# A change to a kernel

A Trainium2 kernel in raw Bass. Each change is traced through the code before it is run; then its result is given, and at the end why.

## The inputs

From the reference program:

~~~python
D_MODEL = 1024
BATCH = 1
SEQ = 256
DEPTH = 2
GRID_W = 64
CTX_LEN = 256
BLOCK = 128
EPS = 1e-6
ROPE_THETA = 10000.0
A_HEADS = 8
A_KV_HEADS = 2
A_HEAD_DIM = 128
A_Q = A_HEADS * A_HEAD_DIM
A_KV = A_KV_HEADS * A_HEAD_DIM
B_WIDTH = 512
B_CONV = 31
EVEN_IN = A_Q + 2 * A_KV + 2 * B_WIDTH
EVEN_OUT = A_Q + B_WIDTH
C_HEADS = 16
C_KV_HEADS = 2
C_HEAD_DIM = 64
C_WINDOW = 128
C_Q = C_HEADS * C_HEAD_DIM
C_KV = C_KV_HEADS * C_HEAD_DIM
D_INNER = 1024
D_HEAD_DIM = 64
D_HEADS = D_INNER // D_HEAD_DIM
D_STATE = 128
D_GROUPS = 2
D_CONV = 5
D_CHUNK = 128
D_XBC = D_INNER + 2 * D_GROUPS * D_STATE
ODD_CTX_LO = C_Q
ODD_CTX_HI = C_Q + 2 * C_KV + D_XBC + 2 * D_HEADS
ODD_IN = ODD_CTX_HI + D_INNER
ODD_OUT = C_Q + D_INNER
FFN_HIDDEN = -(-8 * D_MODEL // (3 * 256)) * 256
kernel_name = 'hybrid_prefix_diffusion_trunk'
~~~

The reference program's inputs, by name, type and shape:

~~~text
x: float32 [1, 256, 1024]
c: float32 [1, 1024]
ctx: float32 [1, 256, 1024]
c_ctx: float32 [1024]
mod_w: float32 [2, 1024, 6144]
mod_b: float32 [2, 6144]
norm1_g: float32 [2, 1024]
norm2_g: float32 [2, 1024]
ffn_w_in: float32 [2, 1024, 5632]
ffn_w_out: float32 [2, 2816, 1024]
ev_w_in: float32 [1, 1024, 2560]
ev_w_out: float32 [1, 1536, 1024]
ev_q_g: float32 [1, 128]
ev_k_g: float32 [1, 128]
ev_dw_w: float32 [1, 31, 512]
ev_dw_b: float32 [1, 512]
ev_cn_g: float32 [1, 512]
ev_cn_b: float32 [1, 512]
od_w_in: float32 [1, 1024, 3872]
od_w_out: float32 [1, 2048, 1024]
od_q_g: float32 [1, 64]
od_k_g: float32 [1, 64]
od_sink: float32 [1, 16]
od_conv_w: float32 [1, 5, 1536]
od_conv_b: float32 [1, 1536]
od_dt_bias: float32 [1, 2, 16]
od_A_log: float32 [1, 2, 16]
od_D: float32 [1, 16]
od_gnorm_g: float32 [1, 1024]
~~~

## The kernel

This version passes the check below. Parts that the changes do not touch are left out, as marked.

~~~python
import math
from contextlib import ExitStack
import numpy as np
import concourse.bass as bass
# ... lines 5 to 10 stand in the diff
P = 128
D = 1024
KD = D // P
LAT = 256
CTX = 256
T = LAT + CTX
TT = T // P
LT = LAT // P
# ... lines 19 to 25 left out
C_HEADS, C_HD, C_WINDOW = 16, 64, 128
# ... lines 27 to 91 left out
DWB, CNG, CNB, CVB, GNG, CVEC, AQG, AKG, CQG, CKG, CVW = 128, 132, 136, 140, 152, 160, 176, 177, 178, 179, 180
DWW = 240
VEC_N = 364
SH1, SC1, G1, SH2, SC2, G2 = 0, 8, 16, 24, 32, 40
class Chain:
    def __init__(self, eng, sem):
        self.eng, self.sem, self.n = eng, sem, 0
    def mark(self, ins):
        ins.then_inc(self.sem, 1)
        self.n += 1
        return self.n
    def need(self, count):
        self.eng.wait_ge(self.sem, count)
# ... lines 105 to 108 left out
def build_trunk(nc, a, out):
    with ExitStack() as ctx:
        def sem(name):
            return ctx.enter_context(nc.semaphore(name))
        def psum(name, shape):
            return ctx.enter_context(nc.psum_tensor(name, shape, F32))
# ... lines 115 to 118 left out
        def region(size):
            start = place[0]
            place[0] += (size + 31) // 32 * 32
            assert place[0] <= base + room, (place[0], base + room)
            return start
        def view(name, shape, offset, dtype=F32):
            return nc.alloc_sbuf_tensor_at(name, [P] + list(shape), dtype, offset=offset)
        r_x, r_h, r_big = region(KD * T * 4), region(2 * KD * T * 4), region(2 * 12 * T * 4)
        r_raw, r_split = region(RAW_SLOTS * 8192), region(4 * 8192)
        r_const, r_misc = region(CONST_N * 4), region(29632)
        X = view("X", [KD, T], r_x)
        Hhi = view("Hhi", [KD, T], r_h, F32R)
        Hlo = view("Hlo", [KD, T], r_h + KD * T * 4, F32R)
        hid_hi = view("hid_hi", [12, T], r_big, F32R)
        hid_lo = view("hid_lo", [12, T], r_big + 12 * T * 4, F32R)
        mixC_hi = view("mixC_hi", [16, LAT], r_big, F32R)
        mixC_lo = view("mixC_lo", [16, LAT], r_big + 16 * LAT * 4, F32R)
# ... lines 136 to 139 left out
        modc = view("modc", [512], region(2048))
        vec = view("vec", [VEC_N], region(VEC_N * 4))
        cvec = view("cvec", [KD, 32], region(1024))
        mod = view("mod", [DEPTH, 48, 2], region(768))
# ... lines 144 to 150 stand in the diff
        assert VEC_N == DWW + B_CONV * BT
        xin = view("xin", [TT, D], r_h)
        vrow = view("vrow", [3, P], r_big)
        x_rms = view("x_rms", [KD, T], r_h + KD * T * 4)
# ... lines 155 to 166 left out
        V = view("V", [TT, A_KV * A_HD], r_big + 8 * T * 4)
        Y = view("Y", [BT, T], r_big + 20 * T * 4)
        prob = view("prob", [3, T], r_h)
# ... lines 170 to 176 left out
        Q = view("Q", [KD, LAT], r_misc)
        Kc = view("Kc", [T], r_misc + 8192)
        K2 = view("K2", [2, T], r_misc + 10240)
        Vc = view("Vc", [TT, 2 * C_HD], r_misc + 14336)
# ... lines 181 to 184 left out
        dts = view("dts", [8, TT * 32], r_misc + 24576)
# ... lines 186 to 188 left out
        XC = view("XC", [10, T], r_xc)
        Cc = view("Cc", [S_GROUPS, LAT], r_xc + 10 * T * 4)
        HF = view("HF", [2, KD, T], r_h)
        XS = [HF[:, t // 2, 4 * (t % 2):4 * (t % 2) + 4, LAT:T] for t in range(TT)]
        XDT = [[HF[:, c, 4 * d:4 * d + 4, 0:LAT] for d in range(2)] for c in range(LT)]
        state = view("state", [4, 2, 512], r_big)
        Btok = view("Btok", [TT, S_GROUPS * S_STATE], r_big + 12288)
        XW = view("XW", [2, S_INNER], r_big + 16384)
# ... lines 197 to 204 stand in the diff
        CB = X[:, :, LAT:LAT + P]
        sqQ = [X[:, 2 * i:2 * i + 2, LAT:T] for i in range(2)]
        sqK = X[:, 4:6, LAT:T]
# ... lines 208 to 215 stand in the diff
        def cst(name, lo=0, hi=None, p0=0, p1=P):
            s, n = CONST_COLS[name]
            return const[p0:p1, s + lo:s + (n if hi is None else hi)]
# ... lines 219 to 228 stand in the diff
            if name not in S:
                S[name] = sem(name)
            return S[name]
        raw_loaded = [s(f"raw_loaded{i}") for i in range(RAW_SLOTS)]
# ... lines 233 to 244 left out
        C_Q = C_HEADS * C_HD
        C_X = C_Q + 4 * C_HD
# ... lines 247 to 261 left out
        NW = lambda: sum(i[0] == "w" for i in stream)
# ... lines 263 to 275 left out
        C_OUT = NW()
# ... lines 277 to 313 left out
        def _(sp):
            for t in range(0, TT, LT):
                src = (a["x"] if t < LT else a["ctx"])[0]
                sp.dma_start(xin[:, t:t + LT, :], src.rearrange("(t p) d -> p t d", p=P)).then_inc(s("x_loaded"), 16)
# ... lines 318 to 381 left out
            sp.wait_ge(s("out_stored"), 16 * 2 * LT)
        def splitters(eng, kind):
            def split(w, it=None):
                r = w_raw[w]
                kt, cols = (8, BC) if it is not None else (stream[r][3], stream[r][5])
                n = kt * cols
                if kind == "hi":
                    eng.wait_ge(raw_loaded[r % RAW_SLOTS], at(16 * (r // RAW_SLOTS + 1), it, 16))
                    if w >= 2:
                        eng.wait_ge(block_done, at(w - 1, it, 4))
                    nc.scalar.activation(w_hi[:, w % 2, 0:n], raw[:, r % RAW_SLOTS, 0:n], ACT.Copy).then_inc(hi_split, 1)
                else:
                    eng.wait_ge(hi_split, at(w + 1, it, 4))
                    nc.vector.tensor_tensor(w_lo[:, w % 2, 0:n], raw[:, r % RAW_SLOTS, 0:n],
                                            w_hi[:, w % 2, 0:n].bitcast(F32), ALU.subtract).then_inc(lo_split, 1)
# ... lines 397 to 442 left out
        def _(pool):
            step = Chain(pool, s("pool_step"))
            nc.gpsimd.memset(U[:, :, :, :], 0.0).then_inc(s("pads_A"), 1)
            def norm_lo(n, t):
                for f in range(KD):
# ... lines 448 to 452 left out
                    nc.gpsimd.tensor_tensor(Hlo[:, f, 0:t], n_h[:, f % 4, 0:t], Hhi[:, f, 0:t].bitcast(F32),
                                            ALU.subtract).then_inc(s("h_lo"), 1)
# ... lines 455 to 489 left out
            pool.wait_ge(block_done, C_OUT)
# ... lines 491 to 506 left out
        def _(act):
            step = Chain(act, s("act_step"))
            split = splitters(act, "hi")
# ... lines 510 to 517 left out
            def square(n, f, t, updates=0):
# ... lines 519 to 522 left out
                A(n_sq[:, f % 2, 0:t], X[:, f, 0:t], ACT.Square).then_inc(s("sq_ready"), 1)
            for f in range(1, KD, 2):
                act.wait_ge(s("xT_done"), f + 1)
                A(X[:, f, :], acc[:, f % 4, :], ACT.Copy).then_inc(s("xT_act"), 1)
# ... lines 527 to 535 left out
            def norm(n, t, block):
                root(n, t)
                split(block)
                for f in range(KD):
                    act.wait_ge(s("h_ready"), KD * n + f + 1)
                    A(Hhi[:, f, 0:t], n_h[:, f % 4, 0:t], ACT.Copy).then_inc(s("h_hi"), 1)
            root(0, T)
            split(0)
            for f in range(KD):
                act.wait_ge(s("h_ready"), f + 1)
                A(Hhi[:, f, :], n_h[:, f % 4, :], ACT.Copy).then_inc(s("h_hi"), 1)
            nk = 0
            for n, (kind, _, _) in enumerate(blocksA):
# ... lines 549 to 552 left out
                if kind == "g":
                    A(sgate[:, 2 * n:2 * n + 2, :], acc[:, lo:lo + 2, :], ACT.Sigmoid).then_inc(read_act, 1)
                if kind in ("k", "q"):
# ... lines 556 to 561 left out
                    A(QK[:, 2 * nk:2 * nk + 2, :], acc[:, lo:lo + 2, :], ACT.Copy,
                      scale=vec[:, g0:g0 + 1]).then_inc(read_act, 1)
# ... lines 564 to 570 left out
            A(qsc[:, :, :], p5[:, 0:64].rearrange("p (t h) -> p t h", t=TT), ACT.Sqrt, scale=1.0 / A_HD,
              bias=epsc[:, 0:1]).then_inc(s("qsc_root"), 1)
            def attention(layer, units, O_hi, tile_units, pr, prT, nk_of, qcol, at_end, sink=None, between=None):
                n0 = layer * 32
                def out_hi(tile):
                    act.wait_ge(s("pv_done"), n0 + tile_units * (tile + 1))
                    w = tile_units * P if layer == 0 else LAT
                    A(O_hi[:, tile, 0:w], po[tile % 2][:, 0:w], ACT.Copy).then_inc(s("o_hi"), 1)
                def exp(u):
                    n = n0 + u
                    act.wait_ge(s("nb_ready"), n + 1)
                    if u >= 3:
                        act.wait_ge(s("pT_done"), n - 2)
                    c0, nkt = nk_of(u)
                    A(pr[:, u % 3, c0 * P:T], sbank[u % 3][:, c0 * P:T], ACT.Exp, scale=qcol(u),
                      bias=sm[:, u % 3, 1:2], accum_out=sm[:, u % 3, 2:3]).then_inc(s("exp_done"), 1)
                    if sink is not None:
                        A(sm[:, u % 3, 3:4], sink(u), ACT.Exp, bias=sm[:, u % 3, 1:2]).then_inc(s("sink_done"), 1)
                exp(0)
                for u in range(units):
                    if u + 1 < units:
                        exp(u + 1)
                    copy_T(u, n0 + u, nk_of, prT)
                    if u % tile_units == 1 and u > tile_units:
                        out_hi(u // tile_units - 1)
                    if between is not None:
                        between(u)
                at_end()
                out_hi(units // tile_units - 1)
            def copy_T(u, n, nk_of, prT):
# ... lines 601 to 604 left out
                A(prT[:, u % 2, 0:w], acc[:, 2 + u % 2, 0:w], ACT.Copy).then_inc(s("pT_copied"), 1)
# ... lines 606 to 611 left out
            def conv_activation():
                split(A_OUT + 1)
                act.wait_ge(s("var_mm"), BT)
                A(l_rt[:, :], pmod[:, :], ACT.Sqrt, scale=1.0 / B_WIDTH, bias=epsc[:, 0:1]).then_inc(s("lrt_ready"), 1)
                for n, i in enumerate(CONV_ORDER):
# ... lines 617 to 620 left out
                    step(A(yz[:, i % 2, :], yc[:, i, :], ACT.Silu, scale=vec[:, CNG + i:CNG + i + 1],
                           bias=vec[:, CNB + i:CNB + i + 1]))
                    A(hid_hi[:, 8 + i, :], yz[:, i % 2, :], ACT.Copy).then_inc(s("mixA_hi"), 1)
# ... lines 624 to 637 left out
            def ffn(l, t):
                w = FF[l][1]
                for half, nt in enumerate(HALF):
                    def gate(w, q, it, pair, per):
# ... lines 642 to 644 left out
                        A(f_gate[:, :, 0:t], acc[:, 0:2, 0:t], ACT.Silu).then_inc(read_act, 1)
                    def up(w, q, it, pair, per, hcol):
                        split(w + q + 2, it)
                        act.wait_ge(read_dve, at(FFN_READS[l][2 * half]["dve"] + pair + 1, it, per))
                        A(hcol, f_h[:, :, 0:t], ACT.Copy).then_inc(s("hid_hi_done"), 1)
# ... lines 650 to 655 left out
                    if nt % 4:
                        p_ = nt // 2 - 1
# ... lines 658 to 679 left out
            def xs_copy(k):
                act.wait_ge(s("xsT_done"), k + 1)
                A(xs_half(k), XS_BANK[k][:, :].rearrange("p (b n) -> p b n", b=2), ACT.Copy).then_inc(s("xs_act"), 1)
            for n, (kind, _, _) in enumerate(blocksC):
# ... lines 684 to 686 left out
                if n == 4:
# ... lines 688 to 691 left out
                    A(dts[:, 2, 0:32], ALOG, ACT.Exp).then_inc(s("spexp_ready"), 1)
# ... lines 693 to 704 left out
                if kind == "x":
# ... lines 706 to 716 left out
                    else:
                        A(XB[:, 10:12, 0, 2:2 + LAT], acc[:, lo:lo + 2, 0:LAT], ACT.Copy).then_inc(read_act, 1)
                elif kind == "dt":
                    A(dtT[0:32, :], acc[0:32, lo, :], ACT.Copy).then_inc(read_act, 1)
                elif kind == "kv":
                    step(A(sqK, acc[:, lo, :].rearrange("p (s t) -> p s t", s=2), ACT.Square))
                    step(A(Kc[:, :], acc[:, lo, :], ACT.Copy, scale=vec[:, CKG:CKG + 1]))
                    A(vT[:, :], acc[:, lo + 1, :], ACT.Copy).then_inc(read_act, 1)
                elif kind == "q":
# ... lines 726 to 730 left out
                    if nq == 0:
# ... lines 732 to 735 left out
                        A(Vc[:, :, :], pmod[:, :].rearrange("p (t n) -> p t n", t=TT), ACT.Copy).then_inc(s("v_ready"), 1)
# ... lines 737 to 742 left out
                elif kind == "z":
                    f = 2 * (n - 12)
                    A(Z[:, f:f + 2, :], acc[:, lo:lo + 2, 0:LAT], ACT.Silu).then_inc(read_act, 1)
            for k in range(4):
                act.wait_ge(s("xw_used"), (2, 2, 5, 5)[k])
                A(state[:, k // 2 * 2, k % 2, :], stbank[k // 2 * 4 + k % 2], ACT.Copy).then_inc(s("state_act"), 1)
            act.wait_ge(s("xw_used"), 6)
            def square_y(b):
                for f in (2 * b, 2 * b + 1):
# ... lines 752 to 754 left out
                    A(ysq[:, f % 2, :], XC[:, f, 0:LAT], ACT.Square).then_inc(s("ysq_ready"), 1)
            for k in range(16):
                act.wait_ge(s("seg_ready"), k + 1)
                A(seg[:, k % 4, :], seg[:, k % 4, :], ACT.Exp).then_inc(s("decay_ready"), 1)
                if k >= 4:
                    act.wait_ge(s("inter_mm"), k - 3)
                A(Cd[:, k % 4, :], RB[k % 3][:, :], ACT.Exp).then_inc(s("cexp_ready"), 1)
                if k % 4 == 1 and k > 4:
                    square_y(k // 4 - 1)
            square_y(3)
            act.wait_ge(s("qsc_copied"), 1)
# ... lines 766 to 779 stand in the diff
            act.wait_ge(s("oT_done1"), 4 * LT)
            A(otile[:, 1, 512:1024], OUT_BANK[1][1][:, :], ACT.Copy).then_inc(s("out_ready1"), 1)
        @block.vector
        def _(dve):
            step = Chain(dve, s("dve_step"))
            split = splitters(dve, "lo")
# ... lines 786 to 789 left out
            V_.tensor_copy(vec[:, :], p7[:, 0:VEC_N]).then_inc(s("vec_ready"), 1)
            for f in range(0, KD, 2):
                dve.wait_ge(s("xT_done"), f + 1)
                V_.tensor_copy(X[:, f, :], acc[:, f % 4, :]).then_inc(s("xT_dve"), 1)
            GROUPS = [(l, j) for l in range(DEPTH) for j in range(3)]
            def mod_copy(n):
                dve.wait_ge(mod_used, KD * (n + 1))
                V_.tensor_copy(modc[:, :], pmod[:, :]).then_inc(s("modc_ready"), 1)
            def mod_final(n):
                l, j = GROUPS[n]
                dve.wait_ge(s("modT_done"), n + 1)
                for v in range(2):
                    src = pmod[:, :].rearrange("p (b g c) -> p g b c", b=4, g=4)[:, :, :, v]
                    b0 = MODB + 48 * l + 16 * j
                    step(V_.tensor_tensor(mod[:, l, 16 * j:16 * j + 16, v].rearrange("p (g b) -> p g b", g=4), src,
                                          vec[:, b0:b0 + 16].rearrange("p (g b) -> p g b", g=4), ALU.add))
                norm_of = {0: (2 * l, SC1, N1G), 2: (2 * l + 1, SC2, N2G)}.get(j)
                if norm_of:
                    k, sc, g0 = norm_of
                    for v in range(2):
                        step(V_.scalar_tensor_tensor(out=gain[:, k, :, v], in0=mod[:, l, sc:sc + KD, v], scalar=1.0,
                                                     in1=vec[:, g0 + KD * l:g0 + KD * (l + 1)], op0=ALU.add,
                                                     op1=ALU.mult))
                V_.memset(ysum[:, 0:1], 0.0).then_inc(s("mod_ready"), 1)
            def scaled(f, t, o):
                return V_.tensor_tensor(o, X[:, f, 0:t], p6[:, 0:t], ALU.mult)
            def inverse_root(n, t):
                used = 32 * (t // P)
                dve.wait_ge(s("rt_ready"), n + 1)
                V_.reciprocal(n_rs[0:used, :], n_rt[0:used, :]).then_inc(s("rs_ready"), 1)
# ... lines 820 to 849 left out
            for f in range(2, KD + 2, 2):
# ... lines 851 to 854 left out
                V_.tensor_tensor(Hlo[:, f - 1, :], n_h[:, (f - 1) % 4, :], Hhi[:, f - 1, :].bitcast(F32),
                                 ALU.subtract).then_inc(s("h_lo_dve"), 1)
            def rope(out2, rot, tmp, cos, sin):
                step(V_.tensor_tensor(tmp, rot, sin, ALU.mult))
                step(V_.tensor_tensor(out2, out2, cos, ALU.mult))
                V_.tensor_tensor(out2, out2, tmp, ALU.add).then_inc(s("rope_done"), 1)
# ... lines 861 to 922 left out
            V_.tensor_copy(qrow[0:16, :], p7[0:16, :]).then_inc(s("qrow_ready"), 1)
# ... lines 924 to 929 left out
            V_.tensor_scalar(qsc[:, :, :], qsc[:, :, :], A_HD ** -0.5, None, ALU.mult).then_inc(s("qsc_ready"), 1)
            dve.wait_ge(s("qsc_ready"), 1)
            mod_final(1)
            def attention(layer, O_hi, O_lo, pr, nk_of, qcol, at_end, sink=None, between=None):
                n0 = 32 * layer
                def softmax_step(v, u):
                    if v is not None:
                        dve.wait_ge(s("s_done"), n0 + v + 1)
                        top = step.mark(V_.reduce_max(sm[:, v % 3, 0:1], sbank[v % 3][:, nk_of(v)[0] * P:T], AX.X))
                    if u is not None:
                        dve.wait_ge(s("exp_done"), n0 + u + 1)
                        total = sm[:, u % 3, 2:3]
                        if sink is not None:
                            dve.wait_ge(s("sink_done"), u + 1)
                            total = sm[:, u % 3, 6:7]
                            summed = step.mark(V_.tensor_tensor(total, sm[:, u % 3, 2:3], sm[:, u % 3, 3:4], ALU.add))
                    if v is not None and sink is not None:
                        step.need(top)
                        top = step.mark(V_.tensor_scalar(sm[:, v % 3, 5:6], sm[:, v % 3, 0:1], qcol(v), sink(v), ALU.mult,
                                                         ALU.max))
                    if u is not None:
                        if sink is not None:
                            step.need(summed)
                        inverse = step.mark(V_.reciprocal(sm[:, u % 3, 4:5], total))
                    if v is not None:
                        step.need(top)
                        if sink is not None:
                            ins = V_.tensor_scalar(sm[:, v % 3, 1:2], sm[:, v % 3, 5:6], -1.0, None, ALU.mult)
                        else:
                            ins = V_.tensor_scalar(sm[:, v % 3, 1:2], sm[:, v % 3, 0:1], qcol(v), -1.0, ALU.mult, ALU.mult)
                        ins.then_inc(s("nb_ready"), 1)
                    if u is not None:
                        step.need(inverse)
                        p_ = pr[:, u % 3, nk_of(u)[0] * P:T]
                        V_.tensor_scalar(p_, p_, sm[:, u % 3, 4:5], None, ALU.mult).then_inc(s("p_norm"), 1)
                def out_lo(tile):
                    dve.wait_ge(s("o_hi"), 8 * layer + tile + 1)
                    w = T if layer == 0 else LAT
                    V_.tensor_tensor(O_lo[:, tile, 0:w], po[tile % 2][:, 0:w], O_hi[:, tile, 0:w].bitcast(F32),
                                     ALU.subtract).then_inc(s("o_lo"), 1)
                softmax_step(0, None)
                softmax_step(1, None)
# ... lines 972 to 981 stand in the diff
                        out_lo(u // 4 - 1)
                    if between is not None:
                        between(u)
                at_end()
                out_lo(7)
            def conv_centre(u):
                for i in {21: (0, 1), 22: (2, 3)}.get(u, ()):
                    dve.wait_ge(s("mu_mm"), 1)
                    V_.scalar_tensor_tensor(out=yc[:, i, :], in0=pmod[:, :], scalar=-1.0 / B_WIDTH, in1=Y[:, i, :],
                                            op0=ALU.mult, op1=ALU.add).then_inc(s("yc_ready"), 1)
            def conv_norm():
                split(A_OUT + 1)
                dve.wait_ge(s("lrt_ready"), 1)
                step(V_.reciprocal(l_rt[:, :], l_rt[:, :]))
                for i in CONV_ORDER:
                    V_.tensor_tensor(yc[:, i, :], yc[:, i, :], l_rt[:, :], ALU.mult).then_inc(s("yn_ready"), 1)
                for n, i in enumerate(CONV_ORDER):
                    dve.wait_ge(s("mixA_hi"), n + 1)
                    V_.tensor_tensor(hid_lo[:, 8 + i, :], yz[:, i % 2, :], hid_hi[:, 8 + i, :].bitcast(F32),
                                     ALU.subtract).then_inc(s("mixA_lo"), 1)
            attention(0, hid_hi, hid_lo, prob, lambda u: (0, 4) if u % 4 < 2 else (2, 2),
                      lambda u: qsc[:, u % 4, u // 4:u // 4 + 1], conv_norm, between=conv_centre)
            def update(l, g0, pair, m, t, it=None):
                for i in range(2):
                    for v in range(t // LAT):
                        cols = slice(v * LAT, (v + 1) * LAT)
                        if it is None:
                            xs, gt = X[:, m + i, cols], mod[:, l, g0 + m + i, v:v + 1]
                        else:
                            xs = X[:, bass.ds(it * 4 + (m + i), 1), cols].rearrange("p a t -> p (a t)")
                            gt = mod[:, l, bass.ds(it * 4 + (g0 + m + i), 1), v:v + 1].rearrange("p a v -> p (a v)")
                        ins = V_.scalar_tensor_tensor(out=xs, in0=acc[:, 2 * pair + i, cols], scalar=gt, in1=xs,
                                                      op0=ALU.mult, op1=ALU.add)
                ins.then_inc(read_dve, 1)
            def out_projection(w, l, t, first=0):
                for n, (pair, _) in enumerate(OUT_ORDER[l]):
                    if n >= first:
                        split(w + n + 1)
                    if n in (2, 3, 5, 7):
                        dve.wait_ge(block_done, w + n + 1)
                        update(l, G1, pair % 2, 2 * pair, t)
# ... lines 1023 to 1028 stand in the diff
                for half, nt in enumerate(HALF):
                    R = FFN_READS[l][2 * half]
                    def up(w, q, it, pair, per, hi, lo):
                        split(w + q + 1, it)
                        dve.wait_ge(block_done, at(w + q + 1, it, 4))
                        dve.wait_ge(read_act, at(R["act"] + pair + 1, it, per))
                        V_.tensor_tensor(f_h[:, :, 0:t], acc[:, 2:4, 0:t], f_gate[:, :, 0:t], ALU.mult)\
                            .then_inc(read_dve, 1)
                        split(w + q + 2, it)
                        dve.wait_ge(s("hid_hi_done"), at(hid + pair + 1, it, per))
                        V_.tensor_tensor(lo, f_h[:, :, 0:t], hi.bitcast(F32), ALU.subtract).then_inc(s("hid_lo_done"), 1)
                        dve.wait_ge(s("hid_lo_done"), at(hid + pair + 1, it, per))
                    n_in = nt // 4
                    with dve.Fori(0, n_in) as it:
                        for p_ in range(2):
                            cols = bass.ds(it * 4 + 2 * p_, 2)
                            up(w, 2 * p_ + 1, it, p_, 2, hid_hi[:, cols, 0:t], hid_lo[:, cols, 0:t])
                    w += 4 * n_in
                    if nt % 4:
                        p_ = nt // 2 - 1
# ... lines 1049 to 1058 left out
                    else:
                        for q in range(8):
# ... lines 1061 to 1065 left out
                            if l == 1 and q == 6:
                                dve.wait_ge(s("oT_done0"), 4 * LT)
# ... lines 1068 to 1114 left out
            for n, (kind, _, _) in enumerate(blocksC):
                split(w + n + 1)
                if n == 13:
                    dve.wait_ge(s("aux_done"), 10)
                    V_.tensor_copy(qrowC, p7[0:16, 0:LAT]).then_inc(s("qrow_ready"), 1)
# ... lines 1120 to 1138 left out
                if n == 3:
                    dve.wait_ge(s("dtT_done"), 1)
                    dve.wait_ge(s("rows_loaded"), 64)
                    V_.tensor_tensor(dts[:, 0, :].rearrange("p (t h) -> p t h", t=TT),
                                     p7[:, 0:TT * 32].rearrange("p (t h) -> p t h", t=TT),
                                     DTB.unsqueeze(1).to_broadcast([P, TT, 32]), ALU.add).then_inc(s("dt_ready"), 1)
# ... lines 1145 to 1221 left out
            def gate_y(b):
                dve.wait_ge(s("intra_mm"), 4 * b + 4)
                dve.wait_ge(s("inter_mm"), 4 * b + 4)
                for i in range(2):
                    f = 2 * b + i
                    y = XC[:, f, 0:LAT]
                    step(V_.scalar_tensor_tensor(out=y, in0=y, scalar=Dcol[:, f:f + 1],
                                                 in1=acc[:, b, i * LAT:(i + 1) * LAT], op0=ALU.mult, op1=ALU.add))
# ... lines 1230 to 1232 left out
            for k in range(16):
# ... lines 1234 to 1236 left out
                sv = heads4(seg[:, k % 4, :])
                V_.tensor_tensor(sv, sv, CB[:, 4 * d + 2 * c + b // 2, :].unsqueeze(1).to_broadcast([P, 4, P]), ALU.mult)\
# ... lines 1239 to 1243 left out
                    segments(k + 2)
                if k % 4 == 0 and k:
                    gate_y(k // 4 - 1)
            gate_y(3)
# ... lines 1248 to 1272 stand in the diff
            ffn(1, LAT)
            dve.wait_ge(s("oT_done1"), 4 * LT)
            V_.tensor_copy(otile[:, 0, 512:1024], OUT_BANK[1][0][:, :]).then_inc(s("out_ready0"), 1)
        @block.tensor
        def _(pe):
            mm = nc.tensor.matmul
            ident = cst("ident")
            def T_(o, x, n=P):
                return nc.tensor.transpose(o, x, cst("ident", 0, n, 0, n))
            pe.wait_ge(s("const_loaded"), 16)
            pe.wait_ge(s("small_loaded"), 16 * (len(VECTORS) + 4))
            T_(p7[:, 0:128], vrow[:, 0, :])
            T_(p7[:, 128:240], vrow[0:112, 1, :], 112)
            T_(p7[:, 240:364], vrow[0:124, 2, :], 124).then_inc(s("vec_T"), 1)
            pe.wait_ge(s("x_loaded"), 32)
            for f in range(KD):
                if f >= 4:
                    pe.wait_ge(s("xT_act") if f % 2 else s("xT_dve"), (f - 4) // 2 + 1)
                for t in range(TT):
                    ins = T_(acc[:, f % 4, t * P:(t + 1) * P], xin[:, t, f * P:(f + 1) * P])
                ins.then_inc(s("xT_done"), 1)
            def mod_unit(m):
                n, k = m // KD, m % KD
                r = m_raw[m]
                pe.wait_ge(raw_loaded[r % RAW_SLOTS], 16 * (r // RAW_SLOTS + 1))
                if m == 0:
                    pe.wait_ge(s("cvec_ready"), 1)
                if k == 0 and n:
                    pe.wait_ge(s("mod_ready"), n)
                if k == 0 and n == 4:
                    pe.wait_ge(s("yrt_ready"), 1)
                for g in range(4):
                    ins = mm(pmod[32 * g:32 * g + 32, :], cvec[:, k, :], raw[:, r % RAW_SLOTS, g * 512:(g + 1) * 512],
                             start=(k == 0), stop=(k == KD - 1))
                ins.then_inc(mod_used, 1)
            def mod_T(n):
                pe.wait_ge(s("modc_ready"), n + 1)
                for b in range(4):
                    ins = T_(pmod[:, b * P:(b + 1) * P], modc[:, b * P:(b + 1) * P])
                ins.then_inc(s("modT_done"), 1)
# ... lines 1313 to 1405 left out
            def conv_sums(u):
# ... lines 1407 to 1413 left out
                for i in {23: (0, 1), 25: (2, 3)}.get(u, ()):
                    pe.wait_ge(s("yc_ready"), BT)
                    pe.wait_ge(s("yq_ready"), i + 1)
                    mm(pmod[:, :], cst("ones"), yq[:, i % 2, :], start=(i == 0), stop=(i == BT - 1)).then_inc(s("var_mm"), 1)
            def attention(layer, nk_of, scores, value, pr, prT, out_of):
                n0 = 32 * layer
                def S_(u):
                    if u >= 3:
                        pe.wait_ge(s("exp_done"), n0 + u - 2)
                    scores(u).then_inc(s("s_done"), 1)
                def turn(u):
                    pe.wait_ge(s("p_norm"), n0 + u + 1)
                    if u >= 2:
                        pe.wait_ge(s("pT_copied"), n0 + u - 1)
                    c0, nkt = nk_of(u)
                    for j in range(nkt):
                        ins = T_(acc[:, 2 + u % 2, j * P:(j + 1) * P], pr[:, u % 3, (c0 + j) * P:(c0 + j + 1) * P])
                    ins.then_inc(s("pT_done"), 1)
                def pv(u):
                    pe.wait_ge(s("pT_copied"), n0 + u + 1)
                    tile = u // 4
                    if u % 4 == 0 and tile >= 2:
                        pe.wait_ge(s("o_lo"), 8 * layer + tile - 1)
                    c0, nkt = nk_of(u)
                    for j in range(nkt):
                        ins = mm(out_of(u), value(u, c0 + j), prT[:, u % 2, j * P:(j + 1) * P], start=(j == 0),
                                 stop=(j == nkt - 1))
                    ins.then_inc(s("pv_done"), 1)
                S_(0)
                S_(1)
# ... lines 1444 to 1456 stand in the diff
                pv(31)
            def scoresA(u):
                h, t = u // 4, u % 4
                cols = slice(0, T) if t < LT else slice(LAT, T)
                return mm(sbank[u % 3][:, cols], QK[:, A_KV + h, t * P:(t + 1) * P], QK[:, h // 4, cols], start=True,
# ... lines 1462 to 1468 left out
            def out_block(l, n):
                w, kt, hi, lo, t, reads0, waits, norm = OUT[l]
                pair, part = OUT_ORDER[l][n]
                for sem_, count in waits.get(n, ()):
                    pe.wait_ge(sem_, count)
                if n in (4, 6):
                    pe.wait_ge(read_dve, reads0 + pair - 1)
                pe.wait_ge(lo_split, w + n + 1)
                w_h, w_l = split_block(w + n, kt)
                second = n in (2, 3, 5, 7)
                product([acc[:, 2 * (pair % 2) + m, 0:t] for m in range(2)], w_h, w_l,
                        lambda j: (hi[:, kt * part + j, 0:t], lo[:, kt * part + j, 0:t]), kt,
                        first=not second, last=second).then_inc(block_done, 1)
                square_sums(norm, n, t)
            OUT = ((A_OUT, 6, hid_hi, hid_lo, T, after_A_in["dve"],
# ... lines 1484 to 1490 stand in the diff
                      lambda u: po[(u // 4) % 2][:, (u % 4) * P:(u % 4 + 1) * P])
            for n in range(1, 8):
                out_block(0, n)
            def out_turn(half):
                for b in range(4):
# ... lines 1496 to 1498 left out
                    for c in range(LT):
                        T_(OUT_BANK[half][c][:, b * P:(b + 1) * P], X[:, f, c * P:(c + 1) * P])\
                            .then_inc(s(f"oT_done{half}"), 1)
            def ffn(l, t):
                w = FF[l][1]
                hid = sum(HALF) // 2 * l
                for half, nt in enumerate(HALF):
# ... lines 1506 to 1551 left out
            def auxC(m):
                if m == 0:
                    pe.wait_ge(read_act, C_READS[7][1])
                    mm(p5[:, :], cst("pair"), sqK, start=True, stop=True)
                    mm(p6[:, 0:LAT], cst("rotC"), Kc[:, 0:LAT], start=True, stop=True).then_inc(s("aux_done"), 1)
# ... lines 1557 to 1667 left out
            def decays(k):
# ... lines 1669 to 1671 left out
                mm(RB[k % 3][:, :], cst("ones"), rx[:, k % 4, :], start=True, stop=True).then_inc(s("R_mm"), 1)
# ... lines 1673 to 1682 left out
            for k in range(16):
# ... lines 1684 to 1690 left out
                for h in range(4):
                    ins = mm(outs[h], XDT[c][d][:, b, h * S_HD:(h + 1) * S_HD], seg[:, k % 4, h * P:(h + 1) * P],
                             start=(k % 4 == 0 and h < 2), stop=False, skip_group_check=True)
# ... lines 1694 to 1698 left out
                for h in range(4):
                    hh = 4 * (b % 2) + h
                    ins = mm(outs[h], state[:, st, b // 2, hh * S_HD:(hh + 1) * S_HD], Cd[:, k % 4, h * P:(h + 1) * P],
                             start=False, stop=(k % 4 == 3), skip_group_check=True)
                ins.then_inc(s("inter_mm"), 1)
                if k + 3 < 16:
                    decays(k + 3)
                if k % 4 == 2 and k > 4:
                    sum_y(k // 4 - 1)
            sum_y(3)
# ... lines 1709 to 1725 stand in the diff
            out_turn(1)
SEG = [(b, c, d) for b in range(4) for c, d in ((0, 0), (1, 0), (1, 1), (0, 1))]
SEG_STATE = {(0, 0): 0, (1, 0): 1, (1, 1): 2, (0, 1): 3}
XS_TILES = (2, 3, 0, 1)
# ... lines 1730 to 1735 left out
    (("after", 0, 0),), (("before", 1, 1),),
]
POOL_TAPS = 21
CONV_DVE = (BT - 1) * B_CONV - (B_CONV - POOL_TAPS) + 1
# ... lines 1740 to 1748 stand in the diff
def kernel(**inputs):
    import concourse.bacc as bacc
    from concourse.bass_utils import run_bass_kernel_spmd
    nc = bacc.Bacc("TRN2", target_bir_lowering=False, num_devices=1)
# ... lines 1753 to 1761 left out
~~~

## The check

Each version is built for the chip and then run in the instruction-level simulator with its race detector on. The run must end, and the outputs must be finite and agree with the reference within bounds. A version can fail by a data race, a semaphore race, a deadlock, NaN or inf, wrong values, a read of memory that it has not written, or a refusal by the build. The simulator fills memory that was never written with NaN and refuses most reads of bytes that still belong to an earlier tile.

## Change 1, to the kernel above

~~~diff
--- before.py
+++ after.py
@@ -5,6 +5,7 @@
 from concourse import mybir
 F32 = mybir.dt.float32
 F32R = mybir.dt.float32r
+BF16 = mybir.dt.bfloat16
 ALU = mybir.AluOpType
 ACT = mybir.ActivationFunctionType
 AX = mybir.AxisListType
@@ -144,7 +145,10 @@
         gain = view("gain", [4, KD, 2], region(256))
         rows = view("rows", [96], region(384))
         qsc = view("qsc", [TT, 16], region(256))
-        sm = view("sm", [3, 8], region(96))
+        r_sm = region(192)
+        sm, smC = view("sm", [3, 8], r_sm), view("smC", [3, 8, 2], r_sm)
+        identB = view("identB", [P], region(256), BF16)
+        maskB = view("maskB", [2, P], region(512), BF16)
         ysum = view("ysum", [4], region(32))
         epsc = view("epsc", [1], region(32))
         DTB, ALOG, DSK, SINK = rows[:, 0:32], rows[:, 32:64], rows[:, 64:80], rows[:, 80:96]
@@ -197,8 +201,8 @@
         Cd = view("Cd", [4, 512], r_big + 16384)
         Dcol = view("Dcol", [KD], region(32))
         ysq = view("ysq", [2, LAT], r_misc + 24576 + 512)
-        yrs = view("yrs", [LAT], r_h + 26624)
-        yN = view("yN", [2, LAT], r_h + 27648)
+        yN = view("yN", [KD, LAT], r_h + 20480)
+        yrs = view("yrs", [LAT], r_h + 28672)
         EX = view("EX", [12, 16], r_xc + 22528)
         PL = view("PL", [4, 16], r_xc + 22528 + 768)
         DW = view("DW", [6, 16], r_xc + 22528 + 1024)
@@ -208,8 +212,8 @@
         kroot = X[:, 6:8, LAT:T]
         qrowC = X[0:16, 4, LAT:T]
         ropeC = modc[:, :].rearrange("p (s t) -> p s t", s=2)
-        probC = view("probC", [3, T], r_h + 16384)
-        probTC = view("probTC", [2, T], r_h + 22528)
+        probC = view("probC", [3, 2, T], r_h)
+        probTC = view("probTC", [2, 2, T], r_h + 12288)
         f_gate = view("f_gate", [2, T], r_misc)
         f_h = view("f_h", [2, T], r_misc + 4096)
         otile = view("otile", [LT, D], r_h)
@@ -219,10 +223,11 @@
         acc = psum("acc", [P, 4, 512])
         pmod = psum("pmod", [P, 512])
         p5 = psum("p5", [P, 512])
-        p6 = psum("p6", [P, 512])
-        p7 = psum("p7", [P, 512])
+        p67 = psum("p67", [P, 2, 512])
+        p6, p7 = p67[:, 0, :], p67[:, 1, :]
         sbank = [acc[:, 0, :], acc[:, 1, :], p7[:, :]]
         po = [p5, p6]
+        poC = [p5[:, 0:LAT], p5[:, LAT:2 * LAT]]
         stbank = [acc[:, 0, :], acc[:, 1, :], acc[:, 2, :], acc[:, 3, :], p5[:, :], p6[:, :], pmod[:, :], p7[:, :]]
         S = {}
         def s(name):
@@ -766,14 +771,38 @@
             A(qsc[:, 0:LT, :], qsc[:, 0:LT, :], ACT.Sqrt, scale=1.0 / C_HD, bias=epsc[:, 0:1]).then_inc(s("qsc_root"), 1)
             act.wait_ge(s("ssy_mm"), KD)
             A(yrs[:, :], pmod[:, 0:LAT], ACT.Sqrt, scale=1.0 / S_INNER, bias=epsc[:, 0:1]).then_inc(s("yrt_ready"), 1)
-            def gated_hi(u):
-                if 2 <= u < 2 + KD:
-                    act.wait_ge(s("yn_C"), u - 1)
-                    A(mixC_hi[:, 8 + u - 2, :], yN[:, u % 2, :], ACT.Copy).then_inc(s("mixC_hi_done"), 1)
-            attention(1, 32, mixC_hi, 4, probC, probTC, lambda u: (0, 4),
-                      lambda u: qsc[:, (u // 2) % 2, 2 * (u // 4) + u % 2:2 * (u // 4) + u % 2 + 1],
-                      lambda: split(C_OUT + 1), lambda u: SINK[:, 2 * (u // 4) + u % 2:2 * (u // 4) + u % 2 + 1],
-                      gated_hi)
+            def gated_hi(p):
+                if 1 <= p <= 4:
+                    for f in (2 * p - 2, 2 * p - 1):
+                        act.wait_ge(s("yn_C"), f + 1)
+                        A(mixC_hi[:, 8 + f, :], yN[:, f, :], ACT.Copy).then_inc(s("mixC_hi_done"), 1)
+            def exp_pair(p):
+                tile, t = p // 2, p % 2
+                act.wait_ge(s("nbC_ready"), p + 1)
+                if p >= 3:
+                    act.wait_ge(s("pTC_done"), p - 2)
+                for e in range(2):
+                    h = 2 * tile + e
+                    A(probC[:, p % 3, e, :], acc[:, 2 * (p % 2) + e, :], ACT.Exp, scale=qsc[:, t, h:h + 1],
+                      bias=smC[:, p % 3, 1, e:e + 1], accum_out=smC[:, p % 3, 2, e:e + 1]).then_inc(s("expC_done"), 1)
+                act.wait_ge(s("skC_ready"), p + 1)
+                A(smC[:, p % 3, 3, :], smC[:, p % 3, 7, :], ACT.Exp).then_inc(s("sinkC_done"), 1)
+            def out_hi_C(tile):
+                act.wait_ge(s("pvC_done"), 2 * tile + 2)
+                A(mixC_hi[:, tile, :], poC[tile % 2], ACT.Copy).then_inc(s("o_hi"), 1)
+            exp_pair(0)
+            for p in range(PAIRS):
+                if p + 1 < PAIRS:
+                    exp_pair(p + 1)
+                act.wait_ge(s("pTC_done"), p + 1)
+                if p >= 2:
+                    act.wait_ge(s("pvC_done"), p - 1)
+                A(probTC[:, p % 2, :, :], p67[:, :, :], ACT.Copy).then_inc(s("pTC_copied"), 1)
+                if p % 2 == 1 and p > 1:
+                    out_hi_C(p // 2 - 1)
+                gated_hi(p)
+            split(C_OUT + 1)
+            out_hi_C(KD - 1)
             out_projection(C_OUT, 3, LAT, after_C_in["dve"], 1)
             norm(3, LAT, FF[1][1] + 1)
             ffn(1, LAT)
@@ -972,10 +1001,10 @@
                 softmax_step(None, 0)
                 for u in range(32):
                     softmax_step(u + 2 if u + 2 < 32 else None, u + 1 if u + 1 < 32 else None)
-                    if u in MOD_TURN[layer]:
-                        mod_copy(2 + 2 * layer + MOD_TURN[layer].index(u))
-                    if u - 1 in MOD_TURN[layer]:
-                        mod_final(2 + 2 * layer + MOD_TURN[layer].index(u - 1))
+                    if u in MOD_TURN:
+                        mod_copy(2 + MOD_TURN.index(u))
+                    if u - 1 in MOD_TURN:
+                        mod_final(2 + MOD_TURN.index(u - 1))
                     if layer == 0:
                         conv_taps(3 if u % 4 >= 2 else 2)
                     if u % 4 == 1 and u > 4:
@@ -1023,6 +1052,8 @@
             out_projection(A_OUT, 0, T, 1)
             norm(1, T)
             split(FF[0][1] + 1)
+            V_.tensor_copy(identB[:, :], cst("ident")).then_inc(s("maskB_ready"), 1)
+            V_.tensor_copy(maskB[:, :, :], cst("mask").rearrange("p (t n) -> p t n", t=2)).then_inc(s("maskB_ready"), 1)
             def ffn(l, t):
                 w = FF[l][1]
                 hid = sum(HALF) // 2 * l
@@ -1248,25 +1279,66 @@
             dve.wait_ge(s("qsc_root"), 2)
             step(V_.reciprocal(qsc[:, 0:LT, :], qsc[:, 0:LT, :]))
             step(V_.tensor_scalar(qsc[:, 0:LT, :], qsc[:, 0:LT, :], C_HD ** -0.5, None, ALU.mult))
-            def gated_norm(u):
-                if u == 1:
+            def gated_norm(p):
+                if p == 0:
                     dve.wait_ge(s("yrt_ready"), 1)
                     step(V_.reciprocal(yrs[:, :], yrs[:, :]))
-                if 3 <= u < 3 + KD:
-                    f = u - 3
-                    dve.wait_ge(s("mixC_hi_done"), f + 1)
-                    V_.tensor_tensor(mixC_lo[:, 8 + f, :], yN[:, f % 2, :], mixC_hi[:, 8 + f, :].bitcast(F32),
-                                     ALU.subtract).then_inc(s("mixC_lo_done"), 1)
-                    dve.wait_ge(s("mixC_lo_done"), f + 1)
-                if 1 <= u < 1 + KD:
-                    f = u - 1
-                    V_.scalar_tensor_tensor(out=yN[:, f % 2, :], in0=XC[:, f, 0:LAT], scalar=vec[:, GNG + f:GNG + f + 1],
-                                            in1=yrs[:, :], op0=ALU.mult, op1=ALU.mult).then_inc(s("yn_C"), 1)
-                    dve.wait_ge(s("yn_C"), u)
-            attention(1, mixC_hi, mixC_lo, probC, lambda u: (0, 4),
-                      lambda u: qsc[:, (u // 2) % 2, 2 * (u // 4) + u % 2:2 * (u // 4) + u % 2 + 1],
-                      lambda: split(C_OUT + 1), lambda u: SINK[:, 2 * (u // 4) + u % 2:2 * (u // 4) + u % 2 + 1],
-                      gated_norm)
+                if p < 4:
+                    for f in (2 * p, 2 * p + 1):
+                        V_.scalar_tensor_tensor(out=yN[:, f, :], in0=XC[:, f, 0:LAT],
+                                                scalar=vec[:, GNG + f:GNG + f + 1], in1=yrs[:, :], op0=ALU.mult,
+                                                op1=ALU.mult).then_inc(s("yn_C"), 1)
+                if 2 <= p < 6:
+                    for f in (2 * p - 4, 2 * p - 3):
+                        dve.wait_ge(s("mixC_hi_done"), f + 1)
+                        V_.tensor_tensor(mixC_lo[:, 8 + f, :], yN[:, f, :], mixC_hi[:, 8 + f, :].bitcast(F32),
+                                         ALU.subtract).then_inc(s("mixC_lo_done"), 1)
+            def softmax_pairs(v, u):
+                if v is not None:
+                    tile, t, sv = v // 2, v % 2, smC[:, v % 3, :, :]
+                    heads2 = slice(2 * tile, 2 * tile + 2)
+                    dve.wait_ge(s("sC_done"), v + 1)
+                    top = step.mark(V_.reduce_max(sv[:, 0, :], acc[:, 2 * (v % 2):2 * (v % 2) + 2, :], AX.X))
+                if u is not None:
+                    su = smC[:, u % 3, :, :]
+                    dve.wait_ge(s("expC_done"), 2 * u + 2)
+                    dve.wait_ge(s("sinkC_done"), u + 1)
+                    summed = step.mark(V_.tensor_tensor(su[:, 6, :], su[:, 2, :], su[:, 3, :], ALU.add))
+                if v is not None:
+                    step.need(top)
+                    top = step.mark(V_.tensor_tensor(sv[:, 5, :], sv[:, 0, :], qsc[:, t, heads2], ALU.mult))
+                if u is not None:
+                    step.need(summed)
+                    inverse = step.mark(V_.reciprocal(su[:, 4, :], su[:, 6, :]))
+                if v is not None:
+                    step.need(top)
+                    top = step.mark(V_.tensor_tensor(sv[:, 5, :], sv[:, 5, :], SINK[:, heads2], ALU.max))
+                    step.need(top)
+                    V_.tensor_scalar(sv[:, 1, :], sv[:, 5, :], -1.0, None, ALU.mult).then_inc(s("nbC_ready"), 1)
+                    V_.scalar_tensor_tensor(out=sv[:, 7, :], in0=sv[:, 5, :], scalar=-1.0, in1=SINK[:, heads2],
+                                            op0=ALU.mult, op1=ALU.add).then_inc(s("skC_ready"), 1)
+                if u is not None:
+                    step.need(inverse)
+                    for e in range(2):
+                        p_ = probC[:, u % 3, e, :]
+                        V_.tensor_scalar(p_, p_, su[:, 4, e:e + 1], None, ALU.mult).then_inc(s("pC_norm"), 1)
+            def out_lo_C(tile):
+                dve.wait_ge(s("o_hi"), 8 + tile + 1)
+                V_.tensor_tensor(mixC_lo[:, tile, :], poC[tile % 2], mixC_hi[:, tile, :].bitcast(F32), ALU.subtract)\
+                    .then_inc(s("o_lo"), 1)
+            softmax_pairs(0, None)
+            softmax_pairs(1, 0)
+            for p in range(PAIRS):
+                softmax_pairs(p + 2 if p + 2 < PAIRS else None, p + 1 if p + 1 < PAIRS else None)
+                if p in MOD_TURN_C:
+                    mod_copy(4 + MOD_TURN_C.index(p))
+                if p - 1 in MOD_TURN_C:
+                    mod_final(4 + MOD_TURN_C.index(p - 1))
+                if p % 2 == 1 and p > 1:
+                    out_lo_C(p // 2 - 1)
+                gated_norm(p)
+            split(C_OUT + 1)
+            out_lo_C(KD - 1)
             out_projection(C_OUT, 1, LAT, 1)
             norm(3, LAT)
             split(FF[1][1] + 1)
@@ -1444,13 +1516,13 @@
                 for u in range(32):
                     if u + 2 < 32:
                         S_(u + 2)
-                    if u in MOD_STEPS[layer]:
-                        mod_unit(KD * (2 + 2 * layer) + MOD_STEPS[layer][u])
+                    if u in MOD_STEPS:
+                        mod_unit(KD * 2 + MOD_STEPS[u])
                     turn(u)
                     if u:
                         pv(u - 1)
-                    if u in MOD_TURN[layer]:
-                        mod_T(2 + 2 * layer + MOD_TURN[layer].index(u))
+                    if u in MOD_TURN:
+                        mod_T(2 + MOD_TURN.index(u))
                     if layer == 0:
                         conv_sums(u)
                 out_block(layer, 0)
@@ -1484,7 +1556,7 @@
                     {0: ((s("exp_done"), 32), (s("o_lo"), 6)), 1: ((s("pT_copied"), 32),),
                      2: ((s("o_lo"), 8), (s("mixA_lo"), 4))}, 1),
                    (C_OUT, 8, mixC_hi, mixC_lo, LAT, after_C_in["dve"],
-                    {0: ((s("exp_done"), 64), (s("mixC_lo_done"), 8)), 1: ((s("pT_copied"), 64),),
+                    {0: ((s("expC_done"), 2 * PAIRS - 2), (s("mixC_lo_done"), 8)), 1: ((s("expC_done"), 2 * PAIRS),),
                      2: ((s("o_lo"), 16),)}, 3))
             attention(0, lambda u: (0, 4) if u % 4 < 2 else (2, 2), scoresA,
                       lambda u, j: V[:, j, (u // 16) * P:(u // 16 + 1) * P], prob, probT,
@@ -1709,17 +1781,53 @@
             pe.wait_ge(s("k2_ready"), 1)
             pe.wait_ge(s("yg_ready"), KD)
             pe.wait_ge(s("cexp_ready"), 16)
-            def scoresC(u):
-                tile, t, e = u // 4, (u // 2) % 2, u % 2
-                rows_ = slice(64 * e, 64 * e + 64)
-                mm(sbank[u % 3], Q[rows_, tile, t * P:(t + 1) * P], K2[rows_, tile // 4, :], start=True, stop=False,
-                   skip_group_check=True)
+            pe.wait_ge(s("maskB_ready"), 2)
+            def scores_pair(p):
+                tile, t = p // 2, p % 2
+                if p >= 2:
+                    pe.wait_ge(s("expC_done"), 2 * p - 2)
+                for e in range(2):
+                    rows_ = slice(64 * e, 64 * e + 64)
+                    mm(acc[:, 2 * (p % 2) + e, :], Q[rows_, tile, t * P:(t + 1) * P], K2[rows_, tile // 4, :],
+                       start=True, stop=False, skip_group_check=True)
                 o = 1 - t
-                return mm(sbank[u % 3][:, o * P:(o + 1) * P], ident, cst("mask", t * P, (t + 1) * P), start=False,
-                          stop=True, skip_group_check=True)
-            attention(1, lambda u: (0, 4), scoresC, lambda u, j: Vc[:, j, (u // 16) * C_HD:(u // 16 + 1) * C_HD], probC,
-                      probTC, lambda u: po[(u // 4) % 2][64 * (u % 2):64 * (u % 2) + 64,
-                                                       ((u // 2) % 2) * P:((u // 2) % 2 + 1) * P])
+                for e in range(2):
+                    ins = mm(acc[:, 2 * (p % 2) + e, o * P:(o + 1) * P], identB[:, :], maskB[:, t, :], start=False,
+                             stop=True, skip_group_check=True)
+                ins.then_inc(s("sC_done"), 1)
+            def turn_pair(p):
+                pe.wait_ge(s("pC_norm"), 2 * p + 2)
+                if p:
+                    pe.wait_ge(s("pTC_copied"), p)
+                for e in range(2):
+                    for j in range(TT):
+                        ins = T_(p67[:, e, j * P:(j + 1) * P], probC[:, p % 3, e, j * P:(j + 1) * P])
+                ins.then_inc(s("pTC_done"), 1)
+            def pv_pair(p):
+                tile, t = p // 2, p % 2
+                pe.wait_ge(s("pTC_copied"), p + 1)
+                if t == 0 and tile >= 2:
+                    pe.wait_ge(s("o_lo"), 8 + tile - 1)
+                for j in range(TT):
+                    for e in range(2):
+                        ins = mm(poC[tile % 2][64 * e:64 * e + 64, t * P:(t + 1) * P],
+                                 Vc[:, j, tile // 4 * C_HD:(tile // 4 + 1) * C_HD], probTC[:, p % 2, e, j * P:(j + 1) * P],
+                                 start=(j == 0), stop=(j == TT - 1))
+                ins.then_inc(s("pvC_done"), 1)
+            scores_pair(0)
+            scores_pair(1)
+            for p in range(PAIRS):
+                if p + 2 < PAIRS:
+                    scores_pair(p + 2)
+                for k in MOD_STEPS_C.get(p, ()):
+                    mod_unit(KD * 4 + k)
+                turn_pair(p)
+                if p:
+                    pv_pair(p - 1)
+                if p in MOD_TURN_C:
+                    mod_T(4 + MOD_TURN_C.index(p))
+            out_block(1, 0)
+            pv_pair(PAIRS - 1)
             for n in range(1, 8):
                 out_block(1, n)
             ffn(1, LAT)
@@ -1740,9 +1848,12 @@
 OUT_ORDER = ([(0, 0), (1, 0), (0, 1), (1, 1), (2, 0), (2, 1), (3, 0), (3, 1)],
              [(0, 1), (1, 1), (0, 0), (1, 0), (2, 1), (2, 0), (3, 1), (3, 0)])
 CONV_ORDER = (2, 3, 0, 1)
-MOD_STEPS = ({**{u: u for u in range(8)}, **{u: u - 2 for u in range(10, 18)}},
-             {16 * g + u: 8 * g + k for g in range(2) for k, u in enumerate((1, 2, 4, 6, 8, 10, 12, 13))})
-MOD_TURN = ((8, 18), (14, 30))
+MOD_STEPS = {**{u: u for u in range(8)}, **{u: u - 2 for u in range(10, 18)}}
+MOD_TURN = (8, 18)
+PAIRS = C_HEADS * LT // 2
+MOD_STEPS_C = {8 * g + p: [8 * g + k for k in ks] for g in range(2)
+               for p, ks in enumerate(((0,), (1, 2), (3,), (4, 5), (6,), (7,)))}
+MOD_TURN_C = (6, 14)
 INPUTS = ["x", "c", "ctx", "c_ctx", "mod_w", "mod_b", "norm1_g", "norm2_g", "ffn_w_in", "ffn_w_out", "ev_w_in",
           "ev_w_out", "ev_q_g", "ev_k_g", "ev_dw_w", "ev_dw_b", "ev_cn_g", "ev_cn_b", "od_w_in", "od_w_out",
           "od_q_g", "od_k_g", "od_sink", "od_conv_w", "od_conv_b", "od_dt_bias", "od_A_log", "od_D", "od_gnorm_g"]
~~~

### Trace

1. Hunks in order.
   - Imports: adds `BF16`.
   - SBUF: `smC` [3,8,2] is laid over `sm`. `identB` and `maskB` are new bf16 views. `yN` becomes [KD,LAT] at r_h+20480, `yrs` moves to r_h+28672, `probC` [3,2,T] to r_h and `probTC` [2,2,T] to r_h+12288.
   - PSUM: `p6` and `p7` become halves of `p67`. `poC` is two column halves of `p5`.
   - ACT: the layer-1 attention is replaced by pair code (`exp_pair`, `out_hi_C`, `gated_hi`).
   - DVE: the mod tables are split, the casts into `identB` and `maskB` are added, `softmax_pairs` and `out_lo_C` are new, and `gated_norm` is rewritten.
   - PE: `scores_pair`, `turn_pair` and `pv_pair` are new, the `OUT` waits now use `expC_done`, and `MOD_STEPS_C` and `MOD_TURN_C` are added.

2. Space in r_h. `probC` is 3·2·512·4 = 12288 bytes, at 0..12288. `probTC` is 8192, up to 20480. `yN` is 8·256·4 = 8192, up to 28672. `yrs` is 1024, up to 29696. The region is 2·8·512·4 = 32768, so these fit and do not overlap. `smC` needs 3·8·2·4 = 192, which is `region(192)`. The other growth is under 1 KiB.

3. Do the new places overwrite live `HF` data (`XS`, `XDT`)? The last printed readers are the PE matmuls with `XDT[c][d][:, b, ...]`. `probC` is first written after `nbC_ready`, which follows `sC_done`. That is raised by a PE matmul behind all of those, and the Trainium skill's TensorE page says matmuls complete in program order. `yrs` follows `act.wait_ge(s("ssy_mm"), KD)`, and `yN` follows `yrt_ready`. Nothing printed reads `HF` after these points.

4. `identB` and `maskB`: DVE casts fp32 to bf16 and raises `maskB_ready` twice; PE has `pe.wait_ge(s("maskB_ready"), 2)`. The matmul has both operands bf16 and an fp32 PSUM output, which is legal. The score matmul with `start=True` covers the whole bank, and the mask is then added to columns `o*P`. The mask's stored value is left out; an additive mask survives bf16 rounding unless it lies at the fp32 limit.

5. Score banks: pair p takes acc banks 2(p%2) and 2(p%2)+1. Pair 0 uses 0 and 1, pair 1 uses 2 and 3. Pair 2 waits for `expC_done` 2, and pair 15 waits for 28. The DVE maximum of the pair precedes its `nbC_ready`, hence its exp. The earlier gate reads of acc are closed by `pe.wait_ge(s("yg_ready"), KD)`.

6. Transposes: `turn_pair(0)` waits for `pC_norm` 2, and pair p>0 waits for `pTC_copied` p, so p67 is not rewritten before ACT has copied it. `probTC` slot p%2 is rewritten after `pvC_done` p-1, the count of pair p-2. `probC` slot p%3 waits for `pTC_done` p-2. These counts agree at p=3 (1) and p=15 (13).

7. Deadlock check.
   - ACT `exp_pair(0)` needs `nbC_ready` 1 from `softmax_pairs(0, None)`. `softmax_pairs(1, 0)` needs `sC_done` 2 and `expC_done` 2, both available.
   - PE trip 0 needs `expC_done` 2 and `pC_norm` 2. ACT trip 3 needs `pTC_done` 4, hence `pC_norm` 8, from DVE trip 2.
   - DVE trip 3 waits for `o_hi` 9 from ACT trip 3, which needs `pvC_done` 2.
   - The last trip ends with `pv_pair(15)`, then `pvC_done` 16 for tile 7. `out_block(1, 0)` before it needs `expC_done` 30 and `mixC_lo_done` 8, met at DVE trip 5.
   - No cycle appears.

8. DVE chains: each dependent [P,2] step is preceded by `step.need`. `sv[:, 7, :]` reads `sv[:, 5, :]` after `step.need(top)`. ACT reads row 7 after `skC_ready`. Row 3 is awaited through `sinkC_done`. `reduce_max` on [P,2,512] over the innermost dimension gives [P,2]. The arithmetic matches the old form: max(raw·qsc, sink), then its negative, then sink minus it.

9. Mod units: group 4 runs 0; 1,2; 3; 4,5; 6; 7 in trips 0..5, eight units, with the turn in trip 6. `mod_copy(4)` waits for `mod_used` 40 and `mod_final(4)` runs in trip 7. Group 5 begins in trip 8 behind `mod_ready` 5 and ends with `mod_final(5)` in trip 15. The order of units is unchanged.

10. Now `poC = [p5[:, 0:LAT], p5[:, LAT:2 * LAT]]`. One fp32 bank is 512 columns, so both tiles lie in one bank; the old `po = [p5, p6]` used two. Does anything order the PE write of tile 1 against the ACT and DVE reads of tile 0?
    - PE trip 3 issues `turn_pair(3)`, then `pv_pair(2)`: tile 1, t=0, columns 256..383 on partitions 0..127. Its waits are `pTC_copied` 3 and, only for `tile >= 2`, `o_lo`. With tile=1 the second does not apply.
    - ACT trip 3 waits for `pTC_done` 4, copies p67, then `out_hi_C(0)` waits for `pvC_done` 2 and reads p5 columns 0..255 on all partitions.
    - `pv_pair(2)` would raise `pvC_done` to 3, which ACT does not await there. `pTC_copied` 3 comes from the preceding ACT trip and does not cover this read.

11. Next, `pv_pair(3)`: it waits for `pTC_copied` 4, raised by the very copy that stands just before `out_hi_C(0)` in ACT. The PE write to columns 384..511 is thus released as ACT begins reading columns 0..255. `out_lo_C(0)` on DVE waits only for `o_hi` 9. `pv_pair(4)` is the first with an `o_lo` wait (9). So both pairs of tile 1 are unordered against both reads of tile 0.

12. A middle and the last case: tile 4 is read by `out_hi_C(4)` at ACT p=11, while `pv_pair(10)` and `pv_pair(11)` write tile 5, guarded only by `o_lo` 12, which is tile 3. Tile 6 is read at p=15 while `pv_pair(14)` writes tile 7. The pattern repeats for every tile but the last.

13. The columns are disjoint, so the bytes do not clash, and `start=True` clears bits, not data. The skill's PSUM page nevertheless says that a TensorE write and a ScalarE or VectorE read on one bank and quadrant at once collide whichever columns they touch, and that guarding must go by bank and quadrant. All four quadrants are involved here. In the printed base attention code, writers and readers use separate banks, as with `po` and `sbank`.

14. Weighing: space, counts, operand forms and the handover of SBUF hold. The one fault found is the p5 bank shared by PE writes of tile n+1 and ACT/DVE reads of tile n, with no wait between them, first at tile 0 against `pv_pair(2)`. What is open is whether the race detector works by bank or only by bytes; by bytes this version would pass. The forecast is a data race in the form of a PSUM bank conflict, with a pass as the near alternative.

Verdict before the run: it fails with a data race (chance of passing: 44 in 100).

### Result

The version failed with a data race.

~~~text
PsumBankConflict: PSUM bank conflict (core 0): Activation READ(p5) and the earlier PE WRITE(p5) both use PSUM bank 5, partitions 0-31, and nothing orders them: the earlier instruction is PE instruction #4040 and engine Activation is only synchronized with PE instructions through #4033.
Prior Instruction I-8508 :  PE Matmult out=[dt.float32@p5_set+256:[[512, 64], [1, 128]]] in=[dt.float32@probTC_123_set+384:[[2048, 128], [1, 128]], dt.float32@Vc_101_set+384:[[512, 128], [1, 64]]] start_tensor_calc=False stop_tensor_calc=True tile_size=(128, 64) tile_position=(0, 0) 
Current Instruction I-1999 : ACT Activation wait:S[pvC_done]>=2 out=[dt.float32r@mixC_hi_54_set:[[4096, 128], [1, 256]]] in=[dt.float32@p5_set:[[512, 128], [1, 256]], 0, 1, 0] func=ActivationFunctionType.Copy  update:S[o_hi]++1
~~~

## Trying a fix

Steps 10 and 11 found this: PE #4040 is `pv_pair(2)` at j=3, e=0 (p5+256, `probTC`+384), unordered against `out_hi_C(0)`. Its `pvC_done>=2` does not count that pair. #4033 fits `turn_pair(3)`'s last transpose, awaited through `pTC_done` 4.

~~~diff
--- before.py
+++ after.py
@@ -1807,6 +1807,6 @@
                 tile, t = p // 2, p % 2
                 pe.wait_ge(s("pTC_copied"), p + 1)
-                if t == 0 and tile >= 2:
-                    pe.wait_ge(s("o_lo"), 8 + tile - 1)
+                if t == 0 and tile >= 1:
+                    pe.wait_ge(s("o_lo"), 8 + tile)
                 for j in range(TT):
                     for e in range(2):
~~~

Each new tile now waits for `out_lo_C` of the preceding tile, itself behind `out_hi_C`, so no PE write meets a p5 read. For `pv_pair(2)` the count is 9, raised in DVE trip 3; that trip needs `scores_pair(5)` and `exp_pair(4)`, and ACT needs `turn_pair(3)`, all issued earlier. `pv_pair(14)` waits for 15, also in its own trip. No cycle appears; a hidden fault in left-out lines remains the risk. Chance of passing: 83 in 100.

The patched version passed the check.

The run confirms that the `o_lo` wait on the preceding tile removes the conflict and that no deadlock follows; a chip run was not made. The patch cures the fault. It gives up the overlap of PE writes to one half of `poC` with the ACT and DVE reads of the other, so the two halves no longer work as a double buffer. The pair code otherwise stays.

## Why change 1 failed

The deciding rule is the PSUM page's: guard by bank and quadrant, disjoint columns included. Before the change `po = [p5, p6]` gave alternate tiles separate banks, so a wait for the tile before last was enough.

A chip is at risk too: that page measured TensorE-write against ScalarE-read collisions on trn2, with an error status and wrong read data, when the two overlap. This kernel was not run there.

The trace in hindsight. Steps 10, 11 and 13 decided it. Step 14 left open whether the detector works by bank or only by bytes; the result settles that it reports by bank and partitions, since the columns are disjoint.

One false step: step 7 says "The last trip ends with `pv_pair(15)`". The loop's last trip, p=15, ends with `pv_pair(14)`, since 15 is not in `MOD_TURN_C`; `pv_pair(15)` stands after the loop, behind `out_block(1, 0)`. In the same step, "met at DVE trip 5" holds only for `mixC_lo_done` 8; `expC_done` 30 is raised by `exp_pair(14)` in ACT trip 13. The no-cycle finding is unaffected, and the patched version ran to its end.

Step 5's closing of the gate reads by `yg_ready` and step 4's mask value rest on left-out lines.

To carry over. When a change packs two alternating PSUM tiles into column halves of one bank, check that a wait orders each PE write to either half against the other tile's ACT and DVE reads in the same quadrants; a wait sized for two separate banks no longer suffices.
